# A change to a kernel

A Trainium2 kernel in Tile. Each change is traced through the code before it is run; then its result is given, and at the end why.

## The inputs

From the reference program:

~~~python
D_MODEL = 1024
BATCH = 1
SEQ = 1024
DEPTH = 2
GRID_W = 64
CTX_LEN = 256
N_MIXERS = 2
EPS = 1e-6
CHUNK = 128
A_WIDTH = 2 * D_MODEL
A_GROUPS = 8
A_GROUP_DIM = A_WIDTH // A_GROUPS
HEAD_DIM = 64
N_HEADS = D_MODEL // HEAD_DIM
N_KV_HEADS = 4
Q_PER_KV = N_HEADS // N_KV_HEADS
WINDOW = 128
BLOCK = 128
ROPE_THETA = 10000.0
N_FREQ = HEAD_DIM // 4
QKV_DIM = (N_HEADS + 2 * N_KV_HEADS) * HEAD_DIM
FFN_DIM = 2816
CONV_W = 3
N_LAYERS_A = (DEPTH + 1) // 2
N_LAYERS_B = DEPTH // 2
kernel_name = "hybrid_gmlp_swa_convglu_dit"
_drawn_inputs = setup_inputs
def setup_inputs(seed: int = 0) -> dict:
    key = jax.random.key(seed)
    ks = jax.random.split(key, 24)
    n = lambda k, shape: jax.random.normal(k, shape, jnp.float32)
    D, E, F = D_MODEL, A_WIDTH, FFN_DIM
    return {
        "x": n(ks[0], (BATCH, SEQ, D)),
        "c": n(ks[1], (BATCH, D)),
        "ctx": n(ks[2], (BATCH, CTX_LEN, D)),
        "c_ctx": n(ks[3], (D,)),
        "ada_w": n(ks[4], (DEPTH, D, 6 * D)) * (0.5 * D ** -0.5),
        "ada_b": n(ks[5], (DEPTH, 6 * D)) * 0.01,
        "norm_g": 1.0 + 0.05 * n(ks[6], (DEPTH, 4, D)),
        "a_w_in": n(ks[7], (N_LAYERS_A, D, 2 * E)) * D ** -0.5,
        "a_ln_g": 1.0 + 0.05 * n(ks[8], (N_LAYERS_A, E)),
        "a_ln_b": 0.02 * n(ks[9], (N_LAYERS_A, E)),
        "a_w_s": n(ks[10], (N_LAYERS_A, A_GROUPS, CHUNK, CHUNK)) * CHUNK ** -0.5,
        "a_b_s": 1.0 + 0.05 * n(ks[11], (N_LAYERS_A, A_GROUPS, CHUNK)),
        "a_w_out": n(ks[12], (N_LAYERS_A, E, D)) * E ** -0.5,
        "b_w_qkv": n(ks[13], (N_LAYERS_B, D, QKV_DIM)) * D ** -0.5,
        "b_b_qkv": 0.02 * n(ks[14], (N_LAYERS_B, QKV_DIM)),
        "b_sink": n(ks[15], (N_LAYERS_B, N_HEADS)),
        "b_w_o": n(ks[16], (N_LAYERS_B, N_HEADS * HEAD_DIM, D)) * (N_HEADS * HEAD_DIM) ** -0.5,
        "f_w_up": n(ks[17], (DEPTH, D, 2 * F)) * D ** -0.5,
        "f_conv_w": n(ks[18], (DEPTH, CONV_W, F)) * CONV_W ** -0.5,
        "f_conv_b": 0.02 * n(ks[19], (DEPTH, F)),
        "f_w_down": n(ks[20], (DEPTH, F, D)) * F ** -0.5,
    }
def setup_inputs(seed=0):
    import zlib
    import numpy as np
    out = dict(_drawn_inputs(seed))
    spreads = {}
    factors = {'a_ln_g': 5.141, 'a_ln_b': 8.0, 'a_b_s': 5.321, 'b_sink': 8.0, 'f_conv_b': 7.998}
    for name, (base, spread) in spreads.items():
        noise = np.random.default_rng([zlib.crc32(name.encode()), seed]).standard_normal(out[name].shape)
        drawn = base * np.exp(spread * noise) if base else spread * noise
        out[name] = __import__('jax').numpy.asarray(drawn.astype(out[name].dtype))
    for name, factor in factors.items():
        out[name] = (out[name] * factor).astype(out[name].dtype)
    return out
~~~

## The kernel

This version passes the check below. Parts that the changes do not touch are left out, as marked.

~~~python
from contextlib import ExitStack
import numpy as np
import concourse.bass as bass
import concourse.tile as tile
from concourse import mybir
from concourse.masks import make_identity
from concourse._compat import with_exitstack
F32 = mybir.dt.float32
F32R = mybir.dt.float32r
AF = mybir.ActivationFunctionType
ALU = mybir.AluOpType
P = 128
D = 1024
KD = D // P
SEQ = 1024
CTX = 256
E = 2048
FFN = 2816
NF = FFN // P
EPS = 1e-6
# ... lines 21 to 31 left out
):
# ... lines 33 to 45 left out
    V, S, G, T = Engine(nc.vector, "V"), Engine(nc.scalar, "S"), Engine(nc.gpsimd, "G"), Engine(nc.tensor, "T")
    Q = Engine(nc.sync, "Q")
    const = ctx.enter_context(tc.tile_pool(name="const", bufs=1))
    sb = ctx.enter_context(tc.tile_pool(name="sb", bufs=1))
    stage_pool = {}
    def open_pool(name):
        if stage_pool:
            stage_pool.pop("guard").__exit__(None, None, None)
        stage_pool["guard"] = tc.tile_pool(name=name, bufs=1, reuse_waits="tile")
# ... lines 55 to 57 left out
    dr = ctx.enter_context(tc.tile_pool(name="dr", bufs=1, space=bass.MemoryType.DRAM))
    uid = [0]
    def nm(s):
        uid[0] += 1
        return f"{s}_{uid[0]}"
    def t_raw():
        return sb.tile([P, 1024], F32, name=nm("raw"), tag="raw", bufs=3)
    def t_row(dt=F32, shape=(P, 1024)):
        return sb.tile(list(shape), dt, name=nm("row"), tag="row", bufs=10)
    def t_tmp(shape=(P, 648), dt=F32):
        return stage_pool["pool"].tile(list(shape), dt, name=nm("tmp"), tag="tmp", bufs=8)
    def t_big(shape, dt=F32R):
        return stage_pool["pool"].tile(list(shape), dt, name=nm("big"), tag="big", bufs=8)
    def t_act(shape=(P, 2, 644), dt=F32R):
        return stage_pool["pool"].tile(list(shape), dt, name=nm("act"), tag="act", bufs=6)
    def t_y(shape=(P, 5, 1024), dt=F32):
        return stage_pool["pool"].tile(list(shape), dt, name=nm("y"), tag="y", bufs=1)
    def t_acc():
        return stage_pool["pool"].tile([P, 1024], F32, name=nm("acc"), tag="acc", bufs=2)
    def t_gate():
        return sb.tile([P, 1024], F32, name=nm("gate"), tag="gate", bufs=2)
    def t_sm(w=2):
        return sb.tile([P, w], F32, name=nm("sm"), tag="sm", bufs=24)
    def t_w(tag, dt=F32R, shape=(P, 1024)):
        return sb.tile(list(shape), dt, name=nm(tag), tag=tag, bufs=4)
    def psA(shape=(P, 2, 512)):
        return ps.tile(list(shape), F32, name=nm("psA"), tag="psA", bufs=2)
    def psB(shape=(P, 512)):
        return ps.tile(list(shape), F32, name=nm("psB"), tag="psB", bufs=4)
    def wsplit(dview, a):
        raw = t_raw()
        Q.dma_start(raw.rearrange("p (a b) -> p a b", a=a), dview)
        hi, lo = t_w("wh"), t_w("wl")
# ... lines 91 to 98 left out
        T.matmul(p, wh, xh, start=first, stop=False)
        T.matmul(p, wh, xl, start=False, stop=False)
        T.matmul(p, wl, xh, start=False, stop=last)
    vec = lambda v: v.rearrange("(k p) -> k p", p=P)
    def load_rows(dviews):
        R = sum(v.shape[0] for v in dviews)
        rows = t_tmp((P, P))
# ... lines 106 to 110 left out
    def cols_of(rows, R, name, wide=False):
        p = psA((P, P)) if wide else psB((P, P))
        T.transpose(out=p[:, :R], in_=rows[:R, :], identity=ident[:R, :R])
# ... lines 114 to 119 left out
    ones_f = t_tmp((P, P))
    G.memset(ones_f, 1.0)
    S.copy(ones_r, ones_f)
    ones = ones_r.bitcast(F32)
    mhalf = const.tile([P, 1], F32, name="mhalf")
    G.memset(mhalf, -0.5)
    mone = const.tile([P, 2], F32, name="mone")
    G.memset(mone, -1.0)
# ... lines 128 to 132 left out
    slots = {}
    def mod_cols(l, m, s):
        if (l, m) not in slots:
            slots[(l, m)] = len(slots)
        return modc[:, slots[(l, m)], s, :]
    def finish_cols(l, m, s, p, ks):
        dst = mod_cols(l, m, s)[:, ks]
        V.tensor_tensor(out=dst, in0=p, in1=abcols[:, 48 * l + 8 * m:48 * l + 8 * m + 8][:, ks], op=ALU.add)
        if m in (1, 4):
# ... lines 142 to 149 stand in the diff
            for s, acc in zip(streams, accs):
                cc = ccols[:, 8 * s + k:8 * s + k + 1]
                if k == 0:
                    V.tensor_scalar(out=acc, in0=raw, scalar1=cc, scalar2=None, op0=ALU.mult)
                else:
                    V.scalar_tensor_tensor(out=acc, in0=raw, scalar=cc, in1=acc, op0=ALU.mult, op1=ALU.add)
            yield
        if m in (2, 5):
            bb, ng = t_row(), t_row()
            Q.dma_start(bb, ada_b[l, m * D:(m + 1) * D].partition_broadcast(P))
            Q.dma_start(ng, norm_g[l, 1 if m == 2 else 3].partition_broadcast(P))
            for s, acc in zip(streams, accs):
                g = t_gate()
                hi, lo = t_w("wh"), t_w("wl")
                S.copy(hi, acc)
                V.tensor_sub(lo, acc, hi)
                for h in range(2):
                    hs = slice(h * 512, (h + 1) * 512)
                    p = psB()
                    T.matmul(p, ones_r, hi[:, hs], start=True, stop=False)
                    T.matmul(p, ones_r, lo[:, hs], start=False, stop=True)
                    V.tensor_tensor(out=g[:, hs], in0=p, in1=bb[:, hs], op=ALU.add)
                V.tensor_tensor(out=g, in0=g, in1=ng, op=ALU.mult)
                gates[(l, m, s)] = g
        else:
            for s, acc in zip(streams, accs):
                if (l, m) == (0, 0):
                    p = psB()
                    for k in range(KD):
                        T.matmul(p[:, k:k + 1], acc[:, k * P:(k + 1) * P], ones[:, 0:1], start=True, stop=True)
                    finish_cols(l, m, s, p[:, 0:KD], slice(0, KD))
                    continue
                tot = t_sm(KD)
                for q in range(2):
                    p = psB((P, 4, P))
                    for k in range(4):
                        kk = 4 * q + k
                        T.transpose(out=p[:, k, :], in_=acc[:, kk * P:(kk + 1) * P], identity=ident)
                    V.tensor_reduce(out=tot[:, 4 * q:4 * q + 4], in_=p, op=ALU.add, axis=mybir.AxisListType.X)
                finish_cols(l, m, s, tot, slice(0, KD))
        yield
    gates = {}
    def chain(*gens):
        for g in gens:
            yield from g
    def step(gen, n=1):
        for _ in range(n):
            next(gen, None)
    xs = [None] + [dr.tile([10 * P, D], F32, name=f"xs{i}") for i in range(1, 4)]
    xT = [dr.tile([P, KD, 10 * P], F32, name=f"xT{i}") for i in range(4)]
    vscr = [dr.tile([5 * P, E], F32, name=f"vscr{i}") for i in range(2)]
    qscr = dr.tile([SEQ, 2 * D], F32, name="qscr")
    qraw = dr.tile([3, P, 512], F32, name="qraw")
    oscr = dr.tile([P, KD, 2, SEQ], F32, name="oscr")
    actd = dr.tile([NF, P, SEQ], F32, name="actd")
    woscr = dr.tile([2, KD, P, 2, 512], F32, name="woscr")
    def src_row(stage, t):
        if stage == 0:
            return x_in[0, t * P:(t + 1) * P, :] if t < 8 else ctx_in[0, (t - 8) * P:(t - 7) * P, :]
# ... lines 209 to 215 stand in the diff
        S.activation(junk, src, AF.Square, accum_out=ss)
        G.tensor_scalar(out=ss, in0=ss, scalar1=1.0 / D, scalar2=EPS, op0=ALU.mult, op1=ALU.add)
        G.tensor_tensor(out=r, in0=ss, in1=mhalf, op=ALU.pow)
        return r
# ... lines 220 to 232 stand in the diff
    def hk(hb, z, k):
        if (z, k // 2) not in hb:
            hb[z, k // 2] = t_big((P, 2, 648))
        return hb[z, k // 2][:, k % 2, :]
    def build(hb, stage, l, mi, segs, zeros, W):
        tms = {}
        def load(k):
            tms[k] = t_tmp()
            for a, b in zeros:
                G.memset(tms[k][:, a:b], 0.0)
            for col, tok, n in segs:
                Q.dma_start(tms[k][:, col:col + n], xT[stage][:, k, tok:tok + n])
        load(0)
        load(1)
        yield
        for k in range(KD):
            if k + 2 < KD:
                load(k + 2)
            tm = tms.pop(k)
            for col, tok, n in segs:
                s = 0 if tok < SEQ else 1
                V.tensor_scalar(out=tm[:, col:col + n], in0=tm[:, col:col + n],
                                scalar1=mod_cols(l, mi + 1, s)[:, k:k + 1], scalar2=mod_cols(l, mi, s)[:, k:k + 1],
                                op0=ALU.mult, op1=ALU.add)
# ... lines 257 to 259 left out
    def halo(hb, xt, l, mi, c, col):
        tm = t_sm(KD)
        V.tensor_tensor(out=tm, in0=xt[:, :, c], in1=mod_cols(l, mi + 1, 0), op=ALU.mult)
        V.tensor_tensor(out=tm, in0=tm, in1=mod_cols(l, mi, 0), op=ALU.add)
# ... lines 264 to 266 left out
    def up_cols(p, w, hb, c0, hw, halves=(0, 1)):
        wh, wl = w
        for k in range(KD):
            for i, (a, z) in enumerate(((wh, 0), (wh, 1), (wl, 0))):
                b = hk(hb, z, k)
                for h in halves:
                    T.matmul(p[:, h, :hw], a[:, k, :], b[:, c0 + h * hw:c0 + (h + 1) * hw],
                             start=(k == 0 and i == 0), stop=(k == KD - 1 and i == 2))
    def wo_steps():
        for k in range(KD):
            raw = t_raw()
            Q.dma_start(raw, w_o[0, k * P:(k + 1) * P, :])
            hi, lo = t_w("wh"), t_w("wl")
            S.copy(hi, raw)
            V.tensor_sub(lo, raw, hi)
            for z, (w, eng) in enumerate(((hi, S), (lo, G))):
                eng.dma_start(woscr[:, k, :, z, :].rearrange("h p n -> p h n"),
                              w.bitcast(F32).rearrange("p (h n) -> p h n", h=2))
            yield
    active, mode = [], {"wide": False}
    def tick():
        for gen in list(active):
            if next(gen, 1):
                active.remove(gen)
    def flushes(wide=False):
        while active:
            mode["wide"] = wide
# ... lines 294 to 300 stand in the diff
        yield 0
        scaled = V.scalar_tensor_tensor(out=y, in0=y, scalar=r, in1=gate, op0=ALU.mult, op1=ALU.mult)
        if stage != 2:
            tc.keep_in_program_order(scaled)
        V.tensor_tensor(out=xr, in0=xr, in1=y, op=ALU.add)
        yield 0
        normed(xr, y, spare)
# ... lines 308 to 314 stand in the diff
        box = []
        def y():
            if not box:
                box.append(t_y())
            return box[0]
        return y
    def down_group(w, f0, nf, acts, joff, y, first, order, last=None, build=iter(()), mids=()):
        units = {}
        def get(h, u):
# ... lines 324 to 327 left out
        part = {}
        def mms(h, i, fs):
            if (h, i) not in part:
                part[(h, i)] = psB()
            j = joff[i]
            for f in fs:
                wh, wl = get(h, f // 2)
                ah, al = acts[f // 2]
                mm3(part[(h, i)], ah[:, f % 2, j:j + P], al[:, f % 2, j:j + P], wh[:, f % 2, :], wl[:, f % 2, :],
# ... lines 337 to 345 left out
        lead = {i: nf - 2 for i in order[:3]} if last is not None else {}
# ... lines 347 to 363 left out
    def finisher(stage, tiles, y, gate, order, on_flip=None):
# ... lines 365 to 421 left out
        hi, lo = t_w("wh"), t_w("wl")
# ... lines 423 to 426 left out
        raw, hi, lo = raws.pop((nb, u))
# ... lines 428 to 434 left out
        pt, tm = pts[k], t_tmp()
        gg, sh = mod_cols(0, 1, 0)[:, k:k + 1], mod_cols(0, 0, 0)[:, k:k + 1]
# ... lines 437 to 443 left out
        wh, wl = w0[0, k // 2]
# ... lines 445 to 450 left out
        T.transpose(out=p, in_=rows[:R, :], identity=ident[:R, :R])
# ... lines 452 to 460 left out
    b1 = AdaBlock(1, 1)
# ... lines 462 to 466 left out
        V.tensor_scalar(out=xn0[:, i, :], in0=xn0[:, i, :], scalar1=r, scalar2=None, op0=ALU.mult)
# ... lines 468 to 476 left out
    b2 = AdaBlock(2, 2)
# ... lines 478 to 596 left out
    def gmlp(si, hb, tiles, gate, extra, between, pre_last, on_flip=None, head=None):
        order = list(range(5))
        st = const.tile([P, 5, 24], F32, name=nm("st"))
# ... lines 600 to 632 left out
        G.tensor_scalar(out=rs, in0=mv[:, :, 1], scalar1=EPS, scalar2=None, op0=ALU.add)
        G.tensor_tensor(out=rs, in0=rs, in1=mhalf.to_broadcast([P, 5]), op=ALU.pow)
        V.scalar_tensor_tensor(out=nmr, in0=mv[:, :, 0], scalar=-1.0, in1=rs, op0=ALU.mult, op1=ALU.mult)
# ... lines 636 to 657 left out
        def s_part(f, wide=False):
# ... lines 659 to 662 left out
            if wide:
                pw = psA((P, 2, 2, 2 * P))
                pq = [pw[:, 0], pw[:, 1], psB((P, 2, 2 * P))]
            else:
                pq = [psB((P, 2, 2 * P)) for _ in range(3)]
# ... lines 668 to 688 left out
        groups = [(0, 2), (2, 4), (6, 4), (10, 6)]
# ... lines 690 to 711 left out
    def ffn(l, stage, hb, W, nb, tiles, joff, gate, extra, pre_last, n_extra=1):
        hw, nbh = W // 2, 1 if nb <= 512 else 2
        bw = nb // nbh
        halves = tuple(range(nbh))
        order = list(range(len(tiles)))
        y = lazy_y()
        groups = [4, 4, 4, 4, 6]
# ... lines 719 to 721 left out
        def ab(f, fi, acts):
            wa = w_cols(w_up[l], f * P)
            pa = psA()
            up_cols(pa, wa, hb, 0, hw)
            wb = w_cols(w_up[l], FFN + f * P)
# ... lines 727 to 730 left out
            cv = t_tmp()
            c = cv[:, 0:nb]
            G.tensor_scalar(out=c, in0=a[:, 2:2 + nb], scalar1=cw[:, NF + f:NF + f + 1],
                            scalar2=cols["cb", l][:, f:f + 1], op0=ALU.mult, op1=ALU.add)
            V.scalar_tensor_tensor(out=c, in0=a[:, 1:1 + nb], scalar=cw[:, f:f + 1], in1=c,
                                   op0=ALU.mult, op1=ALU.add)
            V.scalar_tensor_tensor(out=c, in0=a[:, 3:3 + nb], scalar=cw[:, 2 * NF + f:2 * NF + f + 1], in1=c,
                                   op0=ALU.mult, op1=ALU.add)
            S.activation(c, c, AF.Gelu_apprx_tanh)
            c2 = c.rearrange("p (a b) -> p a b", a=nbh)
            V.tensor_tensor(out=c2, in0=pb[:, 0:nbh, 0:bw], in1=c2, op=ALU.mult)
            if fi % 2 == 0:
                acts.append((t_act(), t_act()))
            ah, al = acts[-1]
            S.copy(ah[:, fi % 2, 0:nb], c)
            V.tensor_sub(al[:, fi % 2, 0:nb], c, ah[:, fi % 2, 0:nb])
        for gi, gn in enumerate(groups):
            acts, f0 = [], f
            for fi in range(gn):
                ab(f, fi, acts)
                f += 1
                step(extra, n_extra)
                if fi == 0 and pend:
                    pend.pop()()
            if gi < len(groups) - 1:
                pend.append(lambda f0=f0, gn=gn, acts=acts, gi=gi:
                            down_group(w_down[l], f0, gn, acts, joff, y, gi == 0, order))
# ... lines 758 to 764 stand in the diff
        pool = stage_pool["pool"]
        off = {n: 2 if n in ("a11", "a12") else 0 for n in COMBOS}
        HL = {}
        for n in COMBOS:
            for c in range(2):
                HL[n, c] = [pool.tile([P, 2, 512 + off[n]], F32R, name=nm("cmb"), tag="cmb%d_%d%s%d" % (l, z, n, c),
                                      bufs=1) for z in range(2)]
        keep = pool.tile([P, NF], F32, name=nm("keep"), tag="keep", bufs=1)
        def t_s():
            return pool.tile([P, 512], F32, name=nm("s"), tag="s", bufs=2)
# ... lines 775 to 827 stand in the diff
                            w_up[l][:, col:col + P].rearrange("(k p) n -> p k n", p=P))
            def pair(src, names):
                n = src.shape[-1]
                hi, lo = t_w("wh"), t_w("wl")
# ... lines 832 to 844 stand in the diff
            pair(t13[:, 0:1024], ("t1", "t3"))
            yield
# ... lines 847 to 924 stand in the diff
            V.scalar_tensor_tensor(out=c, in0=a[:, 0:N], scalar=cw[:, f:f + 1], in1=c, op0=ALU.mult, op1=ALU.add)
# ... lines 926 to 943 stand in the diff
        ks = list(range(n0, NF)) + list(range(n0))
        NL = 6
        def act_hl(k):
            raw = t_raw()
            Q.dma_start(raw, actd[k])
            hl = [pool.tile([P, 1024], F32R, name=nm("a" + z), tag="a" + z, bufs=8) for z in "hl"]
            split_into(hl, raw)
            return hl
# ... lines 952 to 962 stand in the diff
            banks = [pair[i // 2][:, i % 2, :] for i in range(4)] + [psB() for _ in range(4)]
            ws, hls = {}, {}
            def step_(n, i):
                (ah, al), (wh, wl) = hls[n], ws[n]
                tk = slice(i * P, (i + 1) * P)
                mm3(banks[i], ah[:, tk], al[:, tk], wh, wl, n == 0, n == NF - 1)
            def fetch(n):
                hls[n] = act_hl(ks[n])
                if n % 2 == 0:
                    raw = t_raw()
                    for j in range(2):
                        Q.dma_start(raw[:, j * 512:(j + 1) * 512],
                                    w_down[l][ks[n + j] * P:(ks[n + j] + 1) * P, h * 512:(h + 1) * 512])
                    hi, lo = t_w("wh"), t_w("wl")
                    split_into((hi, lo), raw)
                    for j in range(2):
                        ws[n + j] = hi[:, j * 512:(j + 1) * 512], lo[:, j * 512:(j + 1) * 512]
            nk = NF - NL if h == 1 else NF
# ... lines 981 to 984 left out
            for n in range(nk, NF):
                fetch(n)
            for i in range(8):
# ... lines 988 to 991 left out
                else:
                    xr = t_row()
                    Q.dma_start(xr[:, 0:1024], src_row(stage, i))
                    ss = finish(i, 1, banks[i], parts[i])
                    r = t_sm(1)
                    G.tensor_tensor(out=r, in0=ss, in1=mhalf, op=ALU.pow)
                    for q in range(2):
                        hs = slice(q * 512, (q + 1) * 512)
# ... lines 1000 to 1003 left out
    def gate_of(l, m):
        return lambda t: gates[(l, m, 0 if t < 8 else 1)]
    def flip0():
        xr = {}
# ... lines 1008 to 1053 left out
        G.tensor_tensor(out=w1[:, 0], in0=sv[:, :, 1, :], in1=Sb, op=ALU.mult)
        G.tensor_tensor(out=w1[:, 1], in0=sv[:, :, 0, :], in1=Sb, op=ALU.mult)
        Cc = rp[:, t, o:o + 32].unsqueeze(1).unsqueeze(1).to_broadcast([P, nh, 2, 32])
        V.tensor_tensor(out=dv, in0=sv, in1=Cc, op=ALU.mult)
        V.tensor_tensor(out=dv[:, :, 0, :], in0=dv[:, :, 0, :], in1=w1[:, 0], op=ALU.subtract)
        V.tensor_tensor(out=dv[:, :, 1, :], in0=dv[:, :, 1, :], in1=w1[:, 1], op=ALU.add)
# ... lines 1060 to 1082 left out
        V.tensor_tensor(out=w, in0=w, in1=bqk[:, blk * 512:(blk + 1) * 512], op=ALU.add)
# ... lines 1084 to 1093 left out
        for _ in range(n):
# ... lines 1095 to 1100 left out
    def qkv(hb, tiles, extra, after, park):
        blks = (2, 0, 1)
        nxt = w_rows(w_qkv[0], 0, 2 * 512)
        for bi, blk in enumerate(blks):
            idx = [i for i in range(5) if blk == 2 or tiles[i] < 8]
            pA = psA() if len(idx) > 4 else None
            pl = [psB() if n < 4 else pA[:, 0, :] for n in range(len(idx))]
            for u in range(4):
                wh, wl = nxt
                if u < 3:
                    nxt = w_rows(w_qkv[0], (u + 1) * 256, blk * 512)
                elif bi < 2:
                    nxt = w_rows(w_qkv[0], 0, blks[bi + 1] * 512)
                for k in range(2):
                    kk = 2 * u + k
                    for n, i in enumerate(idx):
                        hs = slice(i * P, (i + 1) * P)
                        mm3(pl[n], hk(hb, 0, kk)[:, hs], hk(hb, 1, kk)[:, hs], wh[:, k, :], wl[:, k, :],
                            kk == 0, kk == KD - 1)
                step(extra)
                run_post(2 if u == 3 else 1)
                after(bi, u)
            pair = None
            for n, i in enumerate(idx):
                if n % 2 == 0:
                    pair = t_act((P, 2, 512), F32)
                w = pair[:, n % 2, :]
                S.copy(w, pl[n])
                if park and bi == 2:
# ... lines 1130 to 1136 stand in the diff
        geo.append((k0, list(range(k0, k1 + 1)) + [8, 9]))
    qrows, qst, at = {}, {}, {}
    KH, KL = {}, {}
    def q_load(j, b):
        qr = t_row()
        Q.dma_start(qr, qscr[j * P:(j + 1) * P, b * 1024:(b + 1) * 1024])
        qrows[(j, b)] = qr
    def q_prep(j, g):
        pq = psB((P, 4, P))
        qr = qrows[(j, g // 2)]
        for h in range(4):
            c = (4 * (g % 2) + h) * P
            T.transpose(out=pq[:, h, :], in_=qr[:, c:c + P], identity=ident)
        qs = t_tmp((P, 4, P), F32R)
        S.copy(qs, pq)
        qst[(j, g)] = qs
    def build_k(t):
        p = psB((P, NKV, P))
        kd = kdup.pop(t)
        cs = slice(t * P, (t + 1) * P)
        for g in range(NKV):
            T.transpose(out=p[:, g, :], in_=kd[:, g].rearrange("p a b -> p (a b)"), identity=ident)
        for g in range(NKV):
            S.copy(KH[g][:, cs], p[:, g, :])
# ... lines 1161 to 1198 left out
    G.affine_select(out=mask, in_=mask, compare_op=ALU.is_ge, fill=BIG, base=0,
                    pattern=[[1, 384]], channel_multiplier=-1)
    G.affine_select(out=mask, in_=mask, compare_op=ALU.is_ge, fill=BIG, base=256,
                    pattern=[[-1, 384]], channel_multiplier=1)
# ... lines 1203 to 1206 left out
    V.tensor_scalar(out=nsnk, in0=snk, scalar1=-1.0, scalar2=None, op0=ALU.mult)
    pairs = [(j, g, pr) for j in range(8) for g in range(4) for pr in range(2)]
    HEAD = 2
    def softmax(Pt, mx, es, dn, h0, NK):
        G.tensor_tensor(out=es, in0=snk[:, h0:h0 + 2], in1=mx[:, 0:2], op=ALU.add)
        for h in range(2):
            S.activation(Pt[h][:, 0:NK], Pt[h][:, 0:NK], AF.Exp, bias=mx[:, h:h + 1], scale=-1.0,
                         accum_out=dn[:, h:h + 1])
        S.activation(es, es, AF.Exp)
        G.tensor_tensor(out=dn, in0=dn, in1=es, op=ALU.add)
        G.tensor_tensor(out=dn, in0=dn, in1=mone, op=ALU.pow)
# ... lines 1218 to 1222 left out
    def att_a(j, g, pr):
# ... lines 1224 to 1253 left out
        for h in range(2):
            V.tensor_tensor_reduce(out=Pt[h][:, 0:NL], in0=sl[:, h, 0:NL], in1=mk_, scale=1.0,
                                   scalar=nsnk[:, h0 + h:h0 + h + 1], op0=ALU.add, op1=ALU.min,
                                   accum_out=mx[:, 2 + h:3 + h])
# ... lines 1258 to 1260 left out
        at[(j, g, pr)] = Pt
# ... lines 1262 to 1277 left out
        at[(j, g, pr)] = (PTh, PTl)
# ... lines 1279 to 1308 left out
    def o_steps(tiles):
        nt = len(tiles)
        ys = [t_acc() for n in range(nt)]
# ... lines 1312 to 1314 left out
        def load(i):
            if i >= 2 * KD:
                return
            h, k = divmod(i, KD)
            w = t_w("wh", F32R, (P, 2, 512))
            Q.dma_start(w.bitcast(F32), woscr[h, k])
            wts[i] = w
            if k % kper == 0:
                oc = sb.tile([P, kper, 2, wd], F32R, name=nm("oc"), tag="raw", bufs=3)
                Q.dma_start(oc.bitcast(F32), oscr[:, k:k + kper, :, cols0:cols0 + wd])
# ... lines 1325 to 1328 left out
        yield
        for h in range(2):
            pacc = psA()
            for k in range(KD):
                load(h * KD + k + 2)
                w, oc = wts.pop(h * KD + k), ocs.pop(h * KD + k)
                for i in range(nt):
                    hs = slice(i * P, (i + 1) * P)
                    mm3(pacc[:, i, :], oc[:, 0, hs], oc[:, 1, hs], w[:, 0], w[:, 1],
                        k == 0, k == KD - 1)
                yield
# ... lines 1340 to 1346 stand in the diff
        if t == 4:
            halos.append(xt)
    LB, LC, LO = 2, 3, 2
    og = chain(*[o_steps(b) for b in ([0, 1], [2, 3], [4, 5])])
    done = 0
    sched = ((20, 36, 0, 19), (36, 52, 19, 19), (52, 66, 38, 19))
    def o_target(i):
        for a, b, lo, n in sched:
            if a <= i < b:
                return lo + n * (i - a + 1) // (b - a)
        return max([lo + n for a, b, lo, n in sched if b <= i], default=0)
    n_pairs = len(pairs)
    for i in range(n_pairs + LC):
# ... lines 1360 to 1383 left out
        while done < o_target(i):
            step(og)
            done += 1
        tick()
    while next(og, 1) is None:
        tick()
    def last_o():
        tiles = sorted(last_rows)
        acc = [psA() for _ in range(2)]
        for k in range(KD):
            raw = t_raw()
            Q.dma_start(raw, w_o[0, k * P:(k + 1) * P, :])
            hi, lo = t_w("wh"), t_w("wl")
            S.copy(hi, raw)
            V.tensor_sub(lo, raw, hi)
            for i, t in enumerate(tiles):
                oh, ol_ = last_rows[t]
                for h in range(2):
                    hs = slice(h * 512, (h + 1) * 512)
# ... lines 1403 to 1417 stand in the diff
_OUTS = [((1, 1024, 1024), 'float32')]
def _rope_table():
    n_freq = HD // 4
    pos = np.arange(SEQ)
    inv = (np.float32(10000.0) ** (-(np.arange(n_freq, dtype=np.float32) / np.float32(n_freq)))).astype(np.float32)
    row = (pos // 64).astype(np.float32)
    col = (pos % 64).astype(np.float32)
    ang = np.concatenate([row[:, None] * inv, col[:, None] * inv], axis=-1).astype(np.float32)
# ... lines 1426 to 1428 left out
def kernel(**inputs):
# ... lines 1430 to 1438 left out
    for name in _INS + ["rope"]:
        a = data[name]
        arrays[f"in_{name}_dram"] = a
        args.append(nc.dram_tensor(f"in_{name}_dram", a.shape, _mybir.dt.from_np(a.dtype), kind="ExternalInput").ap())
    for i, (shape, dtype) in enumerate(_OUTS):
        dt = _mybir.dt.from_np(_np.dtype(dtype))
        args.append(nc.dram_tensor(f"out_{i}_dram", shape, dt, kind="ExternalOutput").ap())
# ... lines 1446 to 1450 left out
~~~

## The check

Each version is built for the chip and then run in the instruction-level simulator with its race detector on. The run must end, and the outputs must be finite and agree with the reference within bounds. A version can fail by a data race, a semaphore race, a deadlock, NaN or inf, wrong values, a read of memory that it has not written, or a refusal by the build. The simulator fills memory that was never written with NaN and refuses most reads of bytes that still belong to an earlier tile. Tile gives a tile its slot at its first write; tiles of one tag take their slots in the order in which the code first writes them, while other ready work may be reordered; a deadlock over slots is found when the kernel is built.

## Change 1, to the kernel above

~~~diff
--- before.py
+++ after.py
@@ -142,8 +142,8 @@
             o = 32 * l + (0 if m == 1 else 16)
             V.scalar_tensor_tensor(out=dst, in0=dst, scalar=1.0, in1=ngcols[:, o:o + 8][:, ks],
                                    op0=ALU.add, op1=ALU.mult)
-    def ada_steps(l, m, streams):
-        accs = [t_acc() for _ in streams]
+    def ada_steps(l, m, streams, space=None):
+        accs = [(space or t_acc)() for _ in streams]
         for k in range(KD):
             raw = t_raw()
             Q.dma_start(raw, ada_w[l, k * P:(k + 1) * P, m * D:(m + 1) * D])
@@ -209,7 +209,7 @@
         return xs[stage][t * P:(t + 1) * P, :]
     nrst = [0]
     def rstd_of(src, spare=None):
-        junk = sb.tile([P, 1024], mybir.dt.bfloat16, name=nm("junk"), tag="junk", bufs=1) if spare else t_tmp((P, 1024), mybir.dt.bfloat16)
+        junk = t_junk() if spare else t_tmp((P, 1024), mybir.dt.bfloat16)
         r = rstT[:, nrst[0]:nrst[0] + 1]
         nrst[0] += 1
         ss = t_sm(1)
@@ -220,13 +220,16 @@
     def normed(src, dst, spare=None):
         r = rstd_of(src, spare)
         G.tensor_scalar(out=dst, in0=src, scalar1=r, scalar2=0.0, op0=ALU.mult, op1=ALU.add)
-    def flip(stage, t, xn, wide=False):
+    def flip(stage, t, xn, wide=False, mod=None):
         xt = t_row(shape=(P, KD, P))
         pw = psA((P, KD, P)) if wide else None
         pq = [pw[:, 4 * q:4 * q + 4, :] if wide else psB((P, 4, P)) for q in range(2)]
         for k in range(KD):
             T.transpose(out=pq[k // 4][:, k % 4, :], in_=xn[:, k * P:(k + 1) * P], identity=ident)
-        for q in range(2):
+        for k in range(KD if mod else 0):
+            gg, sh = (mod_cols(mod[0], m, 0)[:, k:k + 1] for m in (mod[1] + 1, mod[1]))
+            S.activation(xt[:, k, :], pq[k // 4][:, k % 4, :], AF.Identity, bias=sh, scale=gg)
+        for q in range(0 if mod else 2):
             S.copy(xt[:, 4 * q:4 * q + 4, :], pq[q])
         S.dma_start(xT[stage][:, :, t * P:(t + 1) * P], xt)
         return xt
@@ -294,7 +297,33 @@
             tick()
             mode["wide"] = False
             yield
-    def post_norm(stage, t, y, gate, on_flip=None, spare=None):
+    def gated(p, gate, y, part, junk):
+        ss = t_sm(1)
+        S.activation(junk, p, AF.Square, accum_out=ss)
+        V.tensor_tensor(out=y, in0=p, in1=gate, op=ALU.mult)
+        G.tensor_scalar(out=ss, in0=ss, scalar1=1.0 / D, scalar2=part, op0=ALU.mult, op1=ALU.add)
+        return ss
+    def t_junk():
+        return sb.tile([P, 1024], mybir.dt.bfloat16, name=nm("junk"), tag="junk", bufs=1)
+    def late_norm(stage, t, banks, gate, mod, on_flip):
+        xr = t_row()
+        Q.dma_start(xr, src_row(stage, t))
+        y, junk = t_row(), t_junk()
+        ss = EPS
+        for h in range(2):
+            hs = slice(h * 512, (h + 1) * 512)
+            ss = gated(banks[h], gate[:, hs], y[:, hs], ss, junk[:, hs])
+        yield 0
+        r = t_sm(1)
+        G.tensor_tensor(out=r, in0=ss, in1=mhalf, op=ALU.pow)
+        V.scalar_tensor_tensor(out=xr, in0=y, scalar=r, in1=xr, op0=ALU.mult, op1=ALU.add)
+        yield 0
+        normed(xr, y, True)
+        S.dma_start(xs[stage + 1][t * P:(t + 1) * P, :], xr)
+        yield 0
+        xt = flip(stage + 1, t, y, mode["wide"], mod)
+        on_flip(t, xt)
+    def post_norm(stage, t, y, gate, on_flip=None, spare=None, mod=None):
         xr = t_row()
         Q.dma_start(xr, src_row(stage, t))
         r = rstd_of(y, spare)
@@ -308,7 +337,7 @@
         S.dma_start(xs[stage + 1][t * P:(t + 1) * P, :], xr)
         yield 0
         yield 0
-        xt = flip(stage + 1, t, y, mode["wide"])
+        xt = flip(stage + 1, t, y, mode["wide"], mod)
         if on_flip:
             on_flip(t, xt)
     def lazy_y():
@@ -758,7 +787,7 @@
         down_group(w_down[l], f0, gn, acts, joff, y, False, order,
                    finisher(stage, tiles, y, gate, order), pre_last())
     COMBOS = ("a11", "a12", "s1", "s2", "s3", "s4", "a22")
-    def lat_ffn(l, stage, n0, halos, gate, between):
+    def lat_ffn(l, stage, n0, halos, gate, between, steady):
         cw = cols["cw", l]
         cb = cols["cb", l]
         open_pool("up%d" % l)
@@ -775,53 +804,42 @@
         def split_into(dst, src):
             S.copy(dst[0], src)
             V.tensor_sub(dst[1], src, dst[0])
+        A21 = [t_row(F32R, (P, 2, 2, 256)) for c in range(2)] if n0 else None
         def combine(g):
             for c in range(2):
-                rows = [t_row(shape=(P, 2, 2, 256)) for _ in range(4)]
-                a11, a21, a12, a22, s1, s2, s3, s4 = [r[:, i] for r in rows for i in range(2)]
-                for q, halves_ in enumerate(((a11, a21), (a12, a22))):
-                    for i, a in enumerate(halves_):
-                        tok = g * 512 + i * 256
-                        Q.dma_start(a, xT[stage][:, 4 * q + 2 * c:4 * q + 2 * c + 2, tok:tok + 256])
+                tt = [t_row(shape=(P, 2, 512)) for _ in range(2)]
+                for q in range(2):
+                    Q.dma_start(tt[q], xT[stage][:, 4 * q + 2 * c:4 * q + 2 * c + 2, g * 512:(g + 1) * 512])
                 yield
-                for q, halves_ in enumerate(((a11, a21), (a12, a22))):
-                    for i, a in enumerate(halves_):
-                        for kk in range(2):
-                            k = 4 * q + 2 * c + kk
-                            gg, sh = (mod_cols(l, m, 0)[:, k:k + 1] for m in (4, 3))
-                            if q:
-                                S.activation(a[:, kk, :], a[:, kk, :], AF.Identity, bias=sh, scale=gg)
-                            else:
-                                V.tensor_scalar(out=a[:, kk, :], in0=a[:, kk, :], scalar1=gg, scalar2=sh,
-                                                op0=ALU.mult, op1=ALU.add)
-                yield
+                (a11, a21), (a12, a22) = [(t[:, :, 0:256], t[:, :, 256:512]) for t in tt]
+                uw = [t_row(shape=(P, 2, 2, 256)) for _ in range(2)]
+                s1, s2, s3, s4 = [t[:, i] for t in uw for i in range(2)]
                 def put(n, src):
                     o = off[n] + g * 256
                     split_into([HL[n, c][z][:, :, o:o + 256] for z in range(2)], src)
                 put("a11", a11)
                 put("a12", a12)
+                if n0 and g == 0:
+                    split_into([A21[c][:, z] for z in range(2)], a21)
+                put("a22", a22)
+                yield
                 G.tensor_tensor(out=s1, in0=a21, in1=a22, op=ALU.add)
-                G.tensor_tensor(out=s2, in0=s1, in1=a11, op=ALU.subtract)
+                V.tensor_tensor(out=s2, in0=s1, in1=a11, op=ALU.subtract)
                 put("s2", s2)
                 G.tensor_tensor(out=s3, in0=a11, in1=a21, op=ALU.subtract)
+                put("s1", s1)
+                yield
                 put("s3", s3)
-                yield
-                put("s1", s1)
-                put("a22", a22)
-                G.tensor_tensor(out=s4, in0=a12, in1=s2, op=ALU.subtract)
+                V.tensor_tensor(out=s4, in0=a12, in1=s2, op=ALU.subtract)
                 put("s4", s4)
                 yield
         def edge(xt):
-            tm = t_sm(KD)
-            V.tensor_tensor(out=tm, in0=xt[:, :, 0], in1=mod_cols(l, 4, 0), op=ALU.mult)
-            V.tensor_tensor(out=tm, in0=tm, in1=mod_cols(l, 3, 0), op=ALU.add)
             for q, n in enumerate(("a11", "a12")):
                 for c in range(2):
-                    src = tm[:, 4 * q + 2 * c:4 * q + 2 * c + 2]
-                    both = src.unsqueeze(2).to_broadcast([P, 2, 2])
+                    both = xt[:, 4 * q + 2 * c:4 * q + 2 * c + 2, 0:1].to_broadcast([P, 2, 2])
                     V.tensor_copy(HL[n, c][0][:, :, 0:2], both)
                     V.tensor_sub(HL[n, c][1][:, :, 0:2], both, HL[n, c][0][:, :, 0:2])
-        def weights(f, out):
+        def weights(f, out, plain):
             wa, wb = t_raw(), t_raw()
             for w, col in ((wa, f * P), (wb, FFN + f * P)):
                 Q.dma_start(w.rearrange("p (a b) -> p a b", a=KD),
@@ -832,13 +850,20 @@
                 split_into((hi[:, 0:n], lo[:, 0:n]), src)
                 for i, name in enumerate(names):
                     out[name] = [t[:, i * 512:(i + 1) * 512].rearrange("p (k n) -> p k n", n=P) for t in (hi, lo)]
+            if plain:
+                pair(wa, ("b11", "b21"))
+                yield
+                pair(wb, ("b12", "b22"))
+                yield
+                return
             t13, t24 = t_row(), t_row()
             b11, b21, b12, b22 = wa[:, 0:512], wa[:, 512:1024], wb[:, 0:512], wb[:, 512:1024]
             t1, t3, t2, t4 = t13[:, 0:512], t13[:, 512:1024], t24[:, 0:512], t24[:, 512:1024]
             pair(wa, ("b11", "b21"))
             yield
-            for t, x, y_ in ((t1, b12, b11), (t2, b22, t1), (t4, b21, t2)):
-                G.tensor_tensor(out=t, in0=x, in1=y_, op=ALU.subtract)
+            G.tensor_tensor(out=t1, in0=b12, in1=b11, op=ALU.subtract)
+            G.tensor_tensor(out=t2, in0=b22, in1=t1, op=ALU.subtract)
+            V.tensor_sub(t4, b21, t2)
             pair(t24[:, 0:1024], ("t2", "t4"))
             yield
             G.tensor_tensor(out=t3, in0=b22, in1=b12, op=ALU.subtract)
@@ -847,78 +872,7 @@
             pair(b22, ("b22",))
             yield
         ahead = {}
-        def up(f, groups, nxt, fill=iter(())):
-            if not ahead:
-                ahead["W"] = {}
-                for _ in weights(f, ahead["W"]):
-                    pass
-            W = ahead.pop("W")
-            more = iter(())
-            if nxt is not None:
-                ahead["W"] = {}
-                more = weights(nxt, ahead["W"])
-            ng = len(groups)
-            n = 256 * ng
-            lead = 2 if groups == [0] else 0
-            c0 = 256 * groups[0]
-            def product(bank, a, b, fresh):
-                edge_ = lead if a in ("a11", "a12") else 0
-                for k in range(4):
-                    wh, wl = (W[b][z][:, k, :] for z in range(2))
-                    lo = c0 + off[a] - edge_
-                    xh, xl = (HL[a, k // 2][z][:, k % 2, lo:lo + n + edge_] for z in range(2))
-                    out = bank[:, 0:n + edge_]
-                    T.matmul(out, wh, xh, start=fresh and k == 0, stop=False, skip_group_check=True)
-                    T.matmul(out, wh, xl, start=False, stop=False, skip_group_check=True)
-                    T.matmul(out, wl, xh, start=False, stop=k == 3, skip_group_check=True)
-                step(fill)
-            def saved(bank, o=0):
-                s = t_s()[:, 0:n]
-                S.copy(s, bank[:, o:o + n])
-                return s
-            X = psB()
-            product(X, "a11", "b11", True)
-            s1 = saved(X, lead)
-            Y = psB()
-            product(Y, "s2", "t2", True)
-            N = 512 * ng
-            def halves(t):
-                return t.rearrange("p (g h n) -> p g h n", h=2, n=256)
-            def wide(t):
-                return t.rearrange("p (g n) -> p g n", n=256)
-            b = t_row()[:, 0:N]
-            b1, b2 = [halves(b)[:, :, h, :] for h in range(2)]
-            S.copy(b1, wide(Y[:, 0:n]))
-            G.tensor_tensor(out=b1, in0=b1, in1=wide(s1), op=ALU.add)
-            product(X, "a12", "b21", False)
-            a = t_row(shape=(P, 1028))
-            av = halves(a[:, 1:1 + N])
-            S.copy(av[:, :, 0, :], wide(X[:, lead:lead + n]))
-            if groups[0] == 0:
-                G.memset(a[:, 0:1], 0.0)
-            else:
-                G.tensor_copy(a[:, 0:1], keep[:, f:f + 1])
-            if groups[-1] == 1:
-                G.memset(a[:, 1 + N:2 + N], 0.0)
-            else:
-                S.copy(a[:, 1 + N:2 + N], X[:, 1:2])
-            product(Y, "s3", "t3", False)
-            S.copy(b2, wide(Y[:, 0:n]))
-            Z = psB()
-            step(more)
-            product(Z, "s1", "t1", True)
-            s5 = saved(Z)
-            step(more)
-            product(Y, "a22", "t4", False)
-            step(more)
-            V.tensor_tensor(out=av[:, :, 1, :], in0=wide(Y[:, 0:n]), in1=wide(s1), op=ALU.add)
-            if groups == [0]:
-                G.tensor_copy(keep[:, f:f + 1], a[:, N:N + 1])
-            G.tensor_tensor(out=s5, in0=s5, in1=s1, op=ALU.add)
-            product(Z, "s4", "b22", False)
-            step(more)
-            V.tensor_tensor(out=b2, in0=b2, in1=wide(s5), op=ALU.add)
-            V.tensor_tensor(out=b1, in0=wide(Z[:, 0:n]), in1=b1, op=ALU.add)
+        def conv_gate(f, a, N, b, where):
             c = t_row()[:, 0:N]
             G.tensor_scalar(out=c, in0=a[:, 1:1 + N], scalar1=cw[:, NF + f:NF + f + 1], scalar2=cb[:, f:f + 1],
                             op0=ALU.mult, op1=ALU.add)
@@ -926,18 +880,121 @@
             V.scalar_tensor_tensor(out=c, in0=a[:, 2:2 + N], scalar=cw[:, 2 * NF + f:2 * NF + f + 1], in1=c,
                                    op0=ALU.mult, op1=ALU.add)
             S.activation(c, c, AF.Gelu_apprx_tanh)
-            V.tensor_tensor(out=c, in0=c, in1=b, op=ALU.mult)
-            Q.dma_start(actd[f, :, 512 * groups[0]:512 * groups[0] + N], c)
+            cv = c.rearrange("p (h n) -> p h n", n=256) if len(b.shape) == 3 else c
+            V.tensor_tensor(out=cv, in0=cv, in1=b, op=ALU.mult)
+            Q.dma_start(actd[f, :, where:where + N], c)
+        def next_weights(nxt):
+            W = ahead.pop("W")
+            if nxt is None:
+                return W, iter(())
+            ahead["W"] = {}
+            return W, weights(nxt[0], ahead["W"], nxt[1] == "plain")
+        def up_plain(f, nxt, fill):
+            W, more = next_weights(nxt)
+            X, X2, pY = psB(), psB(), psA()
+            Y, Y2 = pY[:, 0, :], pY[:, 1, :]
+            for pair_, half in ((("b11", "b21"), X), (("b12", "b22"), Y)):
+                for q in range(2):
+                    for k in range(4):
+                        wh, wl = (W[pair_[q]][z][:, k, :] for z in range(2))
+                        c, kk = k // 2, k % 2
+                        first = HL["a11" if q == 0 else "a12", c]
+                        second = [A21[c][:, z] for z in range(2)] if q == 0 else [t[:, :, 0:256] for t in HL["a22", c]]
+                        lead = 2 if half is X else 0
+                        for out, src, lo, n in ((half[:, 0:256 + lead], first, 2 - lead, 256 + lead),
+                                                ((X2 if half is X else Y2)[:, 0:256], second, 0, 256)):
+                            st, sp = q == 0 and k == 0, q == 1 and k == 3
+                            xh, xl = (t[:, kk, lo:lo + n] for t in src)
+                            T.matmul(out, wh, xh, start=st, stop=False, skip_group_check=True)
+                            T.matmul(out, wh, xl, start=False, stop=False, skip_group_check=True)
+                            T.matmul(out, wl, xh, start=False, stop=sp, skip_group_check=True)
+                    step(fill)
+                    step(more)
+                if half is X:
+                    a = t_row(shape=(P, 1028))
+                    G.memset(a[:, 0:1], 0.0)
+                    S.copy(a[:, 1:257], X[:, 2:258])
+                    S.copy(a[:, 513:514], X[:, 1:2])
+                    S.copy(a[:, 257:513], X2[:, 0:256])
+                    G.tensor_copy(keep[:, f:f + 1], a[:, 512:513])
+            step(more, 9)
+            conv_gate(f, a, 512, pY[:, :, 0:256], 0)
+        def up(f, groups, nxt):
+            W, more = next_weights(nxt)
+            ng = len(groups)
+            n = 256 * ng
+            c0 = 256 * groups[0]
+            def product(bank, a, b, fresh):
+                for k in range(4):
+                    wh, wl = (W[b][z][:, k, :] for z in range(2))
+                    lo = c0 + off[a]
+                    xh, xl = (HL[a, k // 2][z][:, k % 2, lo:lo + n] for z in range(2))
+                    out = bank[:, 0:n]
+                    T.matmul(out, wh, xh, start=fresh and k == 0, stop=False, skip_group_check=True)
+                    T.matmul(out, wh, xl, start=False, stop=False, skip_group_check=True)
+                    T.matmul(out, wl, xh, start=False, stop=k == 3, skip_group_check=True)
+            N = 512 * ng
+            def halves(t):
+                return t.rearrange("p (g h n) -> p g h n", h=2, n=256)
+            def wide(t):
+                return t.rearrange("p (g n) -> p g n", n=256)
+            X, Y, Z = psB(), psB(), psB()
+            product(X, "a11", "b11", True)
+            s1 = t_s()[:, 0:n]
+            S.copy(s1, X[:, 0:n])
+            product(Y, "s2", "t2", True)
+            b = t_row()[:, 0:N]
+            b1, b2 = [halves(b)[:, :, h, :] for h in range(2)]
+            S.copy(b1, wide(Y[:, 0:n]))
+            G.tensor_tensor(out=b1, in0=b1, in1=wide(s1), op=ALU.add)
+            product(Z, "s1", "t1", True)
+            s5 = t_s()[:, 0:n]
+            S.copy(s5, Z[:, 0:n])
+            G.tensor_tensor(out=s5, in0=s5, in1=s1, op=ALU.add)
+            step(more)
+            product(Y, "s3", "t3", False)
+            S.copy(b2, wide(Y[:, 0:n]))
+            step(more)
+            product(X, "a12", "b21", False)
+            a = t_row(shape=(P, 1028))
+            av = halves(a[:, 1:1 + N])
+            S.copy(av[:, :, 0, :], wide(X[:, 0:n]))
+            if groups[0] == 0:
+                G.memset(a[:, 0:1], 0.0)
+            else:
+                G.tensor_copy(a[:, 0:1], keep[:, f:f + 1])
+            G.memset(a[:, 1 + N:2 + N], 0.0)
+            step(more)
+            product(Z, "s4", "b22", False)
+            V.tensor_tensor(out=b2, in0=b2, in1=wide(s5), op=ALU.add)
+            V.tensor_tensor(out=b1, in0=wide(Z[:, 0:n]), in1=b1, op=ALU.add)
+            step(more, 9)
+            product(Y, "a22", "t4", False)
+            V.tensor_tensor(out=av[:, :, 1, :], in0=wide(Y[:, 0:n]), in1=wide(s1), op=ALU.add)
+            conv_gate(f, a, N, b, 512 * groups[0])
         for _ in combine(0):
             step(between, 2)
         if n0:
             edge(halos[0])
         fill = chain(between, combine(1))
-        jobs = [(f, [0]) for f in range(n0)] + [(f, [0, 1]) for f in range(n0, NF)] + [(f, [1]) for f in range(n0)]
-        for (f, groups), nxt in zip(jobs, jobs[1:] + [(None, None)]):
-            if groups != [0]:
+        halfs = [(f, "g1") for f in range(n0)]
+        jobs = [(f, "plain") for f in range(n0)]
+        for n, f in enumerate(range(n0, NF)):
+            jobs.append((f, "full"))
+            if n % 3 == 2 and halfs:
+                jobs.append(halfs.pop(0))
+        first = weights(jobs[0][0], ahead.setdefault("W", {}), n0 > 0)
+        for _ in first:
+            pass
+        for (f, how), nxt in zip(jobs, jobs[1:] + [None]):
+            if how == "plain":
+                up_plain(f, nxt, fill)
+                continue
+            if fill is not None:
                 step(fill, 100)
-            up(f, groups, nxt[0], fill)
+                fill = None
+            up(f, [1] if how == "g1" else [0, 1], nxt)
+            step(steady)
         open_pool("down%d" % l)
         pool = stage_pool["pool"]
         y = pool.tile([P, 8, 1024], F32, name=nm("y"), tag="y", bufs=1)
@@ -952,11 +1009,7 @@
         def finish(t, h, p, part):
             hs = slice(h * 512, (h + 1) * 512)
             junk = pool.tile([P, 512], mybir.dt.bfloat16, name=nm("junk"), tag="junk", bufs=2)
-            ss = t_sm(1)
-            S.activation(junk, p, AF.Square, accum_out=ss)
-            V.tensor_tensor(out=y[:, t, hs], in0=p, in1=gate(t)[:, hs], op=ALU.mult)
-            G.tensor_scalar(out=ss, in0=ss, scalar1=1.0 / D, scalar2=part, op0=ALU.mult, op1=ALU.add)
-            return ss
+            return gated(p, gate(t)[:, hs], y[:, t, hs], part, junk)
         parts = {}
         for h in range(2):
             pair = [psA() for _ in range(2)]
@@ -1130,7 +1183,7 @@
                     S.dma_start(qraw[tiles[i] - 5], w)
                 else:
                     posts.append(lambda t=tiles[i], blk=blk, w=w: qkv_post(t, blk, w))
-    g1gen = chain(flushes(True), ada_steps(1, 2, (0,)), ada_steps(1, 5, (0,)))
+    g1gen = chain(flushes(True), ada_steps(1, 2, (0,)))
     geo = []
     for j in range(8):
         k0, k1 = max(j - 1, 0), min(j + 1, 7)
@@ -1340,7 +1393,7 @@
             for i in range(nt):
                 S.copy(ys[i][:, h * 512:(h + 1) * 512], pacc[:, i, :])
         for i in range(nt):
-            active.append(post_norm(2, tiles[i], ys[i], gates[(1, 2, 0)], on_flip=on4, spare=tiles[0] >= 4))
+            active.append(post_norm(2, tiles[i], ys[i], gates[(1, 2, 0)], on_flip=on4, spare=tiles[0] >= 4, mod=(1, 3)))
             yield
     halos = []
     def on4(t, xt):
@@ -1403,15 +1456,13 @@
                     mm3(acc[h][:, i, :], oh[:, k, :], ol_[:, k, :], hi[:, hs], lo[:, hs], k == 0, k == KD - 1)
             tick()
             yield
-        ys = [t_row() for _ in tiles]
         for i, t in enumerate(tiles):
-            for h in range(2):
-                S.copy(ys[i][:, h * 512:(h + 1) * 512], acc[h][:, i, :])
-            active.append(post_norm(2, t, ys[i], gates[(1, 2, 0)], on_flip=on4, spare=True))
+            active.append(late_norm(2, t, [acc[h][:, i, :] for h in range(2)], gates[(1, 2, 0)], (1, 3), on4))
+            yield
     tail = last_o()
     while not halos:
         step(tail)
-    lat_ffn(1, 3, 5, halos, gate_of(1, 5), chain(tail, flushes(True)))
+    lat_ffn(1, 3, 5, halos, gate_of(1, 5), chain(tail, flushes(True)), ada_steps(1, 5, (0,), t_row))
     stage_pool["guard"].__exit__(None, None, None)
 _INS = ['x', 'c', 'ctx', 'c_ctx', 'ada_w', 'ada_b', 'norm_g', 'a_w_in', 'a_ln_g', 'a_ln_b', 'a_w_s', 'a_b_s',
         'a_w_out', 'b_w_qkv', 'b_b_qkv', 'b_sink', 'b_w_o', 'f_w_up', 'f_conv_w', 'f_conv_b', 'f_w_down']
~~~

### Trace

1. Hunks in order.
- `ada_steps` gains `space`, so its accumulators may come from `t_row`.
- `rstd_of` uses `t_junk()` (tag "junk", bufs=1).
- `flip` gains `mod`: eight `S.activation(... AF.Identity ...)` out of PSUM replace the two copies.
- `gated`, `t_junk` and `late_norm` are new; `post_norm` passes `mod`.
- `lat_ffn` gains `steady`, two `A21` rows, a `combine` without modulation, a shorter `edge`, a `plain` form of `weights`, `up_plain` (2 psB, 1 psA) and a reordered `up` (3 psB).
- The job list becomes plain, full and "g1", with `step(steady)` after each `up`.
- `finish` calls `gated`. `g1gen` loses `ada_steps(1, 5)`, which becomes `steady` on rows.
- `last_o` hands PSUM banks to `late_norm`.

2. Modulation. xT[3] now holds modulated tokens, `combine` no longer modulates, and `edge` copies `xt[:, ..., 0:1]`, which the flip already scaled. Each token is modulated exactly once. Are `mod_cols(1, 3, 0)` and `(1, 4, 0)` written before the first flip of tile 0? The writers are in lines left out. No printed generator after the attention starts makes them, and nothing printed shows them late.

3. `late_norm`. `ss` starts as EPS and adds sum/D for each half, so r is the same rstd as before; y = p*gate, then `xr = y*r + xr`. Each V instruction has at most one PSUM input. Who releases the two psA tiles of `last_o`? Both generators read their banks in the first tick of `flushes(True)`, before any wide flip asks for psA. The values and the release both hold.

4. `up_plain`. X takes 258 columns from `lo = 0`: columns 0:2 are token 512 and 2:258 are the first 256 tokens. X2 takes a21 and a22, 256 columns. Each is a bank of its own with one `start` at q=0, k=0, and the later matmuls accumulate. The Trainium skill's page on PSUM says the first matmul's flag clears the whole bank on its quadrants, so a shared bank would matter; none is shared here. `a[:, 513:514]` takes X[:, 1:2], and `keep` takes token 511. Correct.

5. `up` algebra. X = a11·b11 and Y = s2·t2, giving b1 = Y + s1. Z = s1·t1, giving s5 = Z + s1. Then Y += s3·t3 and b2 = Y + s5. X += a12·b21 is the first half. Z += s4·b22 and b1 = Z + b1. Y += a22·t4, plus s1, is the second half. These are the four Winograd blocks. The job list has 5 plain jobs and 17 full ones, with a "g1" job after n = 2, 5, 8, 11, 14, so every half is covered.

6. Row slots, 10. `A21` holds two until plain job 4. Could the others block? `tt` needs only the following `uw` and, in `combine(0)`, its own `A21[c]`; `late_norm`'s xr needs only its own y; the halo `xt` needs only `edge`. None of these waits for an `A21` release, so ten slots suffice.

7. wh slots inside `up`. `t_w` has bufs=4, and a full `weights` makes four pairs: b11/b21, t2/t4, t1/t3, b22. The first `step(more)` now comes while all four current tiles are live. Its `hi` is the fifth and waits for the s3·t3 product, the last reader of t1/t3. That product needs Y drained by `S.copy(b1, ...)`, which is earlier, and nothing of the next weights. The second waits for a12·b21, the third for s4·b22, the last for a22·t4. Each of those products uses an X, Y or Z that already has its slot. The chain advances.

8. wh slots at `step(steady)`. Trips 1 to 8 of `ada_steps(1, 5, (0,), t_row)` run k = 0..7 and use only one raw and the row `acc`. Trip 9, after the ninth `up`, takes the branch `if m in (2, 5)`: `hi, lo = t_w("wh"), t_w("wl")`, `S.copy(hi, acc)`, then twice `p = psB()` and `T.matmul(p, ones_r, hi[:, hs], ...)`.

What holds the wh slots there? `up` ended with `step(more, 9)`, which exhausts `weights` for job 10, so `ahead["W"]` holds four wh and four wl tiles. The ninth job's four are finished. The 22 `up` jobs mean a tenth exists, so all four slots belong to the tenth job's weights and ada's `hi` is the fifth tile.

9. Can ada's `hi` get a slot? One must be released by the tenth `up`. Its first release is t1/t3, after s3·t3; b11/b21 goes after a12·b21, b22 after s4·b22, and t2/t4 last. All of these need its own `X, Y, Z = psB(), psB(), psB()`, since a11·b11 opens X and s3·t3 accumulates in Y.

Could those matmuls be moved ahead of ada's? They are ready work, but their psB tiles carry the same tag as ada's two `p` tiles, and tiles of one tag are first written in code order. Ada's `p` stands before X of job 10, and its first write is the matmul that reads `hi`.

So `hi` waits for a wh slot, the slot waits for s3·t3 of job 10, that product waits for Y, Y is first written only after ada's `p`, and `p` waits for `hi`. The circle closes, and free psB banks do not help. In the code before, this generator ran in `g1gen`, away from the `weights` lookahead.

10. Other places. The gate tag has two slots; gate (1,2,0) is last read in `late_norm`, which `step(between, 2)` exhausts before `steady` starts, so gate (1,5,0) has room. During the plain jobs `W` takes two wh tiles and a plain successor two more, so four suffice; `last_o` adds tiles that its own step finishes reading. `gates[(1, 5, 0)]` would exist before `finish` reads it, were trip 9 to complete.

11. Weighing. The arithmetic, indices and row slots hold. The circle of step 9 does not depend on timing: it follows from four wh slots, four lookahead tiles and the first-write order of psB. It should be found when the kernel is built, before any value is compared. The remaining uncertainty is the unseen writer of the modulation columns. The forecast is a deadlock over slots.

Verdict before the run: it deadlocks (chance of passing: 10 in 100).

### Result

The version deadlocked.

~~~text
DeadlockException: Deadlock detected!
Tile wh_3696_23348 (needed by I-23350, InstTensorCopy from kernel.py::41) is waiting for a slot of tag 'wh' of pool 'sb' (bufs=4); all of that tag's slots are held by wh_3683_23260, wh_3685_23280, wh_3688_23301, wh_3690_23319.
Tile raw_3727_23545 (needed by I-23547, InstDMACopy from kernel.py::41) is waiting for a slot of tag 'raw' of pool 'sb' (bufs=3); all of that tag's slots are held by raw_3706_23408, raw_3707_23409, raw_3726_23544.
If the tiles on a line above must be live at the same time, raise bufs= for their tag or give some of them another tag.
  line 1497, in kernel: with _tile.TileContext(nc) as tc:
~~~

## Trying a fix

Steps 8 and 9 found it: `wh_3696_23348` is the `hi` of trip 9, and wh_3683, wh_3685, wh_3688 and wh_3690 are the tenth job's four lookahead tiles. `raw_3727_23545` waits downstream. The repair must give `hi` and `lo` slots outside the lookahead's tags; rows supply them.

~~~diff
--- before.py
+++ after.py
@@ -161,5 +161,5 @@
             for s, acc in zip(streams, accs):
                 g = t_gate()
-                hi, lo = t_w("wh"), t_w("wl")
+                hi, lo = (space(F32R), space(F32R)) if space else (t_w("wh"), t_w("wl"))
                 S.copy(hi, acc)
                 V.tensor_sub(lo, acc, hi)
~~~

With `hi` and `lo` on rows, the two `p` tiles need only banks that the ninth job drains, so the tenth job can open X, Y and Z. At trip 9 the rows are acc, bb, ng, hi, lo, the lookahead's t13 and t24, and the finished job's a, b and c: ten, none waiting on a later job. Unseen writers of modulation columns, or a value fault in the new products, could still show. Chance of passing: 84 in 100.

The patched version passed the check.

The run confirms that placing `hi` and `lo` on rows breaks the circle, and the values agree; the patched version was not run on a chip. The patch cures the fault for the check. The steady generator and the lookahead both stay; trip 9 now takes two more of the ten row slots. The doubt about the unseen writers of the modulation columns did not come true. The try said that the repair must use other tags; the message also names a larger `bufs=` for the tag, so rows are one repair and not the only one that it offers. The larger `bufs=` was not run.

## Why change 1 failed

By the stated rule, tiles of one tag are first written in the order in which the code writes them. Work placed between a prefetch and its consumer must therefore not wait for a slot that only the consumer frees if a tile whose first write hangs on that slot stands ahead of the consumer's tile in another tag. Before the change `ada_steps(1, 5, (0,))` ran in `g1gen`, where no `weights` lookahead held wh tiles.

On a chip. The build stops while the instructions are being ordered, so no program exists and nothing reaches a chip.

The trace in hindsight. The forecast was right, and steps 8 and 9 decided it: they named the trip, the fifth wh tile and the psB order that closes the circle.

Step 8 says that `up` ended with `step(more, 9)`. The a22·t4 product and `conv_gate` still follow it in `up`, but both stand before `step(steady)`, so the count of four lookahead tiles holds.

Step 7's chain inside `up` stands: the tile that waits is ada's, not the lookahead's, and the patched version builds with that chain unchanged.

Step 6 left the rows `acc`, `bb` and `ng` out of its count. The patched version adds `hi` and `lo` to them and still passes with ten slots.

Step 10 weighed only a plain successor; the last plain job's successor takes four wh tiles, and the passing build shows that this too finds its slots.

The failing run ended before any value was compared. The patched version passed, which supports the arithmetic of steps 2 to 5, and the doubt in step 2 about the modulation columns did not come true.

To carry over. When a generator is moved to run between jobs that prefetch into a shared tag, count that tag's slots at every trip of the generator, including its last branch. If the generator needs a slot of that tag, check whether the prefetched tiles are freed only by work whose tiles of another tag come, in code order, after tiles of that other tag that the generator writes only once it has the slot.
